# A change to a kernel

A Trainium2 kernel in Tile for eight cores. Each change is traced through the code before it is run; then its result is given, and at the end why.

## The inputs

From the reference program:

~~~python
D_MODEL = 1024
BATCH = 1
SEQ = 256
DEPTH = 2
N_HEADS = 16
QK_NOPE_DIM = 64
QK_ROPE_DIM = 32
QK_DIM = QK_NOPE_DIM + QK_ROPE_DIM
V_HEAD_DIM = 64
Q_LORA_RANK = 384
KV_LORA_RANK = 256
ROPE_THETA = 10000.0
Q_BLOCK = 128
HYENA_WIDTH = 1024
HYENA_ORDER = 2
SHORT_CONV_WIDTH = 3
FILTER_EMB_DIM = 33
FILTER_HIDDEN = 64
DECAY_TARGET = 1e-2
FAST_DECAY_PCT = 0.3
SLOW_DECAY_PCT = 1.5
N_EXPERTS = 16
EC_CAPACITY_FACTOR = 2
EXPERT_FF = 1408
N_BRANCHES = 2
RMS_EPS = 1e-6
COL_Q = 0
COL_KV = COL_Q + Q_LORA_RANK
COL_KROPE = COL_KV + KV_LORA_RANK
COL_HYENA = COL_KROPE + QK_ROPE_DIM
COL_GATE = COL_HYENA + (HYENA_ORDER + 1) * HYENA_WIDTH
IN_COLS = COL_GATE + N_BRANCHES * D_MODEL
kernel_name = "hybrid_mla_hyena_ec_moe_encoder"
~~~

The reference program's inputs, by name, type and shape, before any split over the cores:

~~~text
x: bfloat16 [1, 256, 1024]
norm1_w: bfloat16 [2, 1024]
w_in: bfloat16 [2, 1024, 5792]
q_a_norm_w: bfloat16 [2, 384]
w_q_b: bfloat16 [2, 384, 1536]
kv_a_norm_w: bfloat16 [2, 256]
w_kv_b: bfloat16 [2, 256, 2048]
q_norm_w: bfloat16 [2, 96]
k_norm_w: bfloat16 [2, 96]
short_conv_w: bfloat16 [2, 3, 3072]
short_conv_b: bfloat16 [2, 3072]
filt_w1: bfloat16 [2, 33, 64]
filt_b1: bfloat16 [2, 64]
filt_freq1: bfloat16 [2, 64]
filt_w2: bfloat16 [2, 64, 64]
filt_b2: bfloat16 [2, 64]
filt_freq2: bfloat16 [2, 64]
filt_w3: bfloat16 [2, 64, 2048]
filt_skip: bfloat16 [2, 2, 1024]
w_attn_branch: bfloat16 [2, 1024, 1024]
w_hyena_branch: bfloat16 [2, 1024, 1024]
w_out: bfloat16 [2, 1024, 1024]
norm2_w: bfloat16 [2, 1024]
router_w: bfloat16 [2, 1024, 16]
expert_w_gate: bfloat16 [2, 16, 1024, 1408]
expert_w_up: bfloat16 [2, 16, 1024, 1408]
expert_w_down: bfloat16 [2, 16, 1408, 1024]
~~~

## The kernel

This version passes the check below. Parts that the changes do not touch are left out, as marked.

~~~python
import math
from contextlib import ExitStack
import ml_dtypes
import numpy as np
import concourse.bass as bass
from concourse import mybir
BF = mybir.dt.bfloat16
F32 = mybir.dt.float32
F16 = mybir.dt.float16
ACT = mybir.ActivationFunctionType
ALU = mybir.AluOpType
AX = mybir.AxisListType
NCORE = 8
ALLC = ("core_a", "core_b", "hbm")
S, D, L = 256, 1024, 2
NLAT = 672
COL_HY, COL_GATE = 672, 3744
FF = 1408
NF = 384
EPS = 1e-6
NR = 8
UNIT = 11264
XS = 1.0 / 16.0
HS = 1.0 / 64.0
def input_shard_spec():
    return {
        "w_q_b": (None, None, ALLC),
        "w_kv_b": (None, None, ALLC),
        "filt_skip": (None, None, ALLC),
        "w_attn_branch": (None, None, ALLC),
        "w_hyena_branch": (None, None, ALLC),
        "w_out": (None, None, ALLC),
        "expert_w_gate": (None, ALLC, None, None),
        "expert_w_up": (None, ALLC, None, None),
        "expert_w_down": (None, ALLC, None, None),
    }
def _tables():
# ... lines 38 to 51 left out
    to = t + S // 2
# ... lines 53 to 68 left out
    M = np.where(t[None, :] < t[:, None], 1.0, -1.0)
    io = np.tile(2.0 * (np.arange(128) % 32) - 256.0, (128, 1))
    cf = np.concatenate([two(np.cos(an)), two(np.sin(an))], 1).astype(np.float32)
    cb = np.concatenate([eye, two(M), io], 1)
    tt = pos / S
# ... lines 74 to 81 left out
def kernel(tc, ins, outs):
    nc = tc.nc
    V, A, G, T, SY = nc.vector, nc.scalar, nc.gpsimd, nc.tensor, nc.sync
# ... lines 85 to 96 left out
    with ExitStack() as es:
        cst = es.enter_context(tc.sbuf_pool(name="cst", bufs=1))
        tiny = es.enter_context(tc.sbuf_pool(name="tiny", bufs=1))
        mp = es.enter_context(tc.sbuf_pool(name="mp", bufs=1))
        pools = {k: es.enter_context(tc.psum_pool(name=k, bufs=n)) for k, n in (("ps", 4), ("ph", 3), ("pf", 1))}
        def pst(shape, dt=F32, name="pst", pool="ps"):
            return pools[pool].tile(shape, dt, name=name, tag=pool)
        def at_(off, shape, dt, name):
            return mp.tile(shape, dt, name=name, tag=name, offset=off)
        O_XT, O_B1, O_B3, O_B4, O_B5, O_T = 0, 4096, 8192, 12288, 16384, 20480
        O_HS1, O_TB = 52256, 56352
        O_RING = O_TB + UNIT
        O_AW = O_RING + NR * UNIT
        O_F = O_RING + (NR - 1) * UNIT
        NOSYNC = mybir.DependencyInfo(mybir.DependencyClass.NoSync, mybir.DependencyReason.DATA)
        SYNC = mybir.DependencyInfo(mybir.DependencyClass.Sync, mybir.DependencyReason.DATA)
        feats = cst.tile([33, 256], F32, name="feats")
        G.dma_start(out=feats[:], in_=feats_d[:, :])
        fw1 = cst.tile([33, L, 64], BF, name="fw1")
        G.dma_start(out=fw1[:], in_=ins["filt_w1"].rearrange("l k n -> k l n"))
        fvb = cst.tile([128, 4], BF, name="fvb")
        cb = cst.tile([128, 768], BF, name="cb")
        A.dma_start(out=cb[:, 0:128], in_=cb_d[:, 0:128])
        x_sb = at_(O_B5, [128, 2, 1024], BF, "x_sb")
        SY.dma_start(out=x_sb[:], in_=ins["x"][0].rearrange("(n p) d -> p n d", p=128))
        n12 = cst.tile([128, 2, L, 8], BF, name="n12")
        A.dma_start(out=n12[:, 0], in_=ins["norm1_w"].rearrange("l (p c) -> p l c", c=8))
        ch = cst.tile([128, 1936], F16, name="ch")
# ... lines 125 to 127 left out
        ones = ch[:, 128:144]
        Fz16 = ch[:, 144:912].rearrange("p (n f) -> p n f", n=2)
        Gi16 = ch[:, 912:1936].rearrange("p (k t) -> p k t", k=4)
        cf = cst.tile([128, 192], F32, name="cf")
# ... lines 132 to 136 left out
        AWL = (
# ... lines 138 to 147 left out
        def load(after, **kw):
            i = SY.dma_start(**kw)
            if after is not None:
                tc.add_manual_dep(i.ins, after.ins.name, SYNC)
        def attn_load(l, names, after=None, qs=(0, 1, 2)):
            wi = ins["w_in"][l].rearrange("(p c) n -> p c n", c=8)
            off = (O_AW, O_RING)[l]
            for nm, shape in AWL:
                if l == 1 and nm == "wab":
                    off = O_AW + 2 * UNIT
                if nm in names:
                    t = aw[l][nm] if nm in aw[l] else at_(off, shape, BF, f"{nm}_{l}")
                    aw[l][nm] = t
                    if nm == "wlat":
                        for h in range(2):
                            load(after, out=t[:, 4 * h : 4 * h + 4], in_=wi[:, 4 * h : 4 * h + 4, 0:NLAT])
# ... lines 164 to 173 left out
        ring = [O_RING + i * UNIT for i in range(NR)]
        AW2 = [O_AW, O_AW + UNIT]
        slots = [ring + [O_TB] + AW2 + [O_B3], ring[3:8] + [O_TB] + AW2 + ring[0:3] + [O_B3]]
        mw = [[{}, {}], [{}, {}]]
        halved = {}
        def moe_load(l, us, after=None, halves=(0, 1)):
            for u in us:
                e, k = divmod(u, 6)
                off = slots[l][u]
                d = mw[l][e]
                nm = f"mw{l}_{u}"
                if k < 4:
                    key, kn = (("expert_w_gate", "wg"), ("expert_w_up", "wu"))[k // 2]
                    c0 = (k % 2) * 4
                    t = halved[nm] if nm in halved else at_(off, [128, 4, FF], BF, nm)
                    wv = ins[key][l, e].rearrange("(p c) n -> p c n", c=8)[:, c0 : c0 + 4]
                    if len(halves) == 2:
                        load(after, out=t[:], in_=wv)
                    else:
                        h = 2 * halves[0]
                        load(after, out=t[:, h : h + 2], in_=wv[:, h : h + 2])
                        halved[nm] = t
                    for i in range(4):
                        d[kn, c0 + i] = t[:, i]
                else:
                    h = k - 4
                    t = at_(off, [128, 11, 512], BF, nm)
                    load(after, out=t[:], in_=ins["expert_w_down"][l, e].rearrange("(p c) n -> p c n", c=11)[:, :, h * 512 : h * 512 + 512])
                    d["wd", h] = t
        attn_load(0, ["wlat"])
        for i, nm in enumerate(("filt_b1", "filt_freq1", "filt_b2", "filt_freq2")):
            SY.dma_start(out=fvb[:, i : i + 1], in_=ins[nm].rearrange("l (p u) -> (l p) u", u=1))
        nl = cst.tile([10, 128], BF, name="nl")
# ... lines 207 to 211 left out
        qkn = cst.tile([128, 2, L * 96], BF, name="qkn")
        SY.dma_start(out=qkn[:, 0], in_=ins["q_norm_w"].rearrange("l d -> (l d)").partition_broadcast(128))
        SY.dma_start(out=qkn[:, 1], in_=ins["k_norm_w"].rearrange("l d -> (l d)").partition_broadcast(128))
        scr = cst.tile([24, 128], BF, name="scr")
# ... lines 216 to 219 left out
        x_own_b = cst.tile([128, 2, 128], BF, name="x_own_b")
# ... lines 221 to 228 left out
        rwc = cst.tile([128, L, 128], BF, name="rwc")
# ... lines 230 to 233 left out
        fw2 = cst.tile([128, 64], BF, name="fw2")
        G.dma_start(out=fw2[:], in_=ins["filt_w2"].rearrange("l k n -> (l k) n"))
        fw3 = cst.tile([128, 2, 128], BF, name="fw3")
        G.dma_start(out=fw3[:], in_=ins["filt_w3"].rearrange("l k (o c) -> (l k) o c", o=2)[:, :, bass.ds(pid * 128, 128)])
        dec = cst.tile([128, 2, 128], F32, name="dec")
        G.dma_start(out=dec[:], in_=dec_d[bass.ds(pid, 1)].rearrange("o p n c -> (o p) n c"))
        skip = cst.tile([1, L, 2, 128], BF, name="skip")
        G.dma_start(out=skip[:], in_=ins["filt_skip"].rearrange("(u l) o c -> u l o c", u=1))
        FS = at_(O_F, [128, 5632], F16, "FS")
        def fs_(o, shape, dt=F32):
            n = int(np.prod(shape[1:])) * (2 if dt == F32 else 1)
            v = FS[0 : shape[0], o // 2 : o // 2 + n]
            if dt == F32:
                v = v.bitcast(F32)
            if len(shape) == 3:
                v = v.rearrange("p (a b) -> p a b", a=shape[1])
            return v
        Fh = fs_(0, [128, 2, 768], F16)
        G.dma_start(out=Fh.rearrange("p n f -> p (n f)"), in_=fh_d[:, :])
        moe_load(0, range(5))
        moe_load(0, (6,))
        def gather16(src, dst, pat="R (p c) t -> S (R p) c t"):
            with tc.collective(replica_groups=groups, shared_outs=[dst[:]], sems=1) as cc:
                (recv,) = cc.sems
                cc.remote_dma_broadcast_einops(dst[:], src[:], remote_sem=recv, repeat=pat, sizes={"p": 16})
                cc.wait_inc(recv, 16, acquire=[dst[:]])
        wn_ = [0]
        ev = [None]
        def warm(n, after, pool="pf"):
            w = pst([128, 256], name=f"warm{wn_[0]}", pool=pool)
            wn_[0] += 1
            for _ in range(n):
                i = T.matmul(w[:], lhsT=zt[:, 0:128], rhs=zt[:], start=True, stop=True)
                tc.add_manual_dep(i.ins, after.ins.name, NOSYNC)
            return i
        rs_n = [0]
        def tn(shape, name, dt=F32, bufs=2):
            return tiny.tile(shape, dt, name=f"{name}_{rs_n[0]}", tag=name, bufs=bufs)
        def rstd_of(parts, o):
            rs_n[0] += 1
            k = o.shape[1]
            v, hv, y = (tn([128, 8], nm)[:, 0:k] for nm in ("rsv", "rsh", "rsy"))
            ti = tn([128, 8], "rsi", I32)[:, 0:k]
            for sl, ssq_ap, n, eps in parts:
                V.tensor_scalar(out=v[:, sl], in0=ssq_ap, scalar1=1.0 / n, scalar2=eps, op0=ALU.mult, op1=ALU.add)
            V.tensor_scalar(out=ti, in0=v.bitcast(I32), scalar1=1, scalar2=None, op0=ALU.logical_shift_right)
            V.tensor_scalar(out=y.bitcast(I32), in0=ti, scalar1=-1.0, scalar2=float(0x5F375A86), op0=ALU.mult, op1=ALU.add)
            V.tensor_scalar(out=hv, in0=v, scalar1=-0.5, scalar2=None, op0=ALU.mult)
            for it in range(2):
                V.tensor_tensor(out=v, in0=y, in1=y, op=ALU.mult)
                V.tensor_tensor(out=v, in0=v, in1=hv, op=ALU.mult)
                V.scalar_tensor_tensor(out=(o if it == 1 else y), in0=v, scalar=1.5, in1=y, op0=ALU.add, op1=ALU.mult)
        ALLS = slice(None)
        def mlp(order, vorder):
            w1f, w2f, w3f = fs_(3072, [33, 128]), fs_(3584, [128, 128]), fs_(4096, [128, 256])
            v, kq, h1, h2 = (fs_(5120 + 1024 * i, [128, 256]) for i in range(4))
            cis = [V.tensor_copy(out=w1f, in_=fw1[:].rearrange("p l n -> p (l n)"))]
            fv = tiny.tile([128, 4], F32, name="fvf")
            cis.append(V.tensor_copy(out=fv[:], in_=fvb[:]))
            V.tensor_scalar(out=fv[:, 1::2], in0=fv[:, 1::2], scalar1=1.0 / (2 * math.pi), scalar2=None, op0=ALU.mult)
            V.memset(w2f, 0.0)
            for l in range(L):
                cw = V.tensor_copy(out=w2f[64 * l : 64 * l + 64, 64 * l : 64 * l + 64], in_=fw2[64 * l : 64 * l + 64, :])
                cis.append(cw)
            cis.append(V.tensor_copy(out=w3f, in_=fw3[:].rearrange("p o c -> p (o c)")))
            for ci in cis:
                tc.add_manual_dep(ci.ins, vorder.ins.name, NOSYNC)
            hin, wm, kk = feats[:], w1f, 33
            for i in range(2):
                p = pst([128, 256], name=f"mlp{i}", pool="pf")
                mi = T.matmul(p[:], lhsT=wm[:kk, :], rhs=hin[:kk, :], start=True, stop=True)
                tc.add_manual_dep(mi.ins, order[i].ins.name, NOSYNC)
                ci = V.tensor_scalar(out=v, in0=p[:], scalar1=fv[:, 2 * i : 2 * i + 1], scalar2=fv[:, 2 * i + 1 : 2 * i + 2], op0=ALU.add, op1=ALU.mult)
                tc.add_manual_dep(ci.ins, vorder.ins.name, NOSYNC)
                V.tensor_scalar(out=kq, in0=v, scalar1=12582912.0, scalar2=-12582912.0, op0=ALU.add, op1=ALU.add)
                V.tensor_tensor(out=v, in0=v, in1=kq, op=ALU.subtract)
                h = (h1, h2)[i]
                A.activation(out=h, in_=v, func=ACT.Sin, scale=6.283185)
                hin, wm, kk = h, w2f, 128
            return h2, w3f
        def filt_a(l, order, h2, w3f):
            hd = fs_(9216, [128, 2, 256])
            ha, rn, hb = fs_(5120, [128, 2, 256], F16), fs_(6144, [128, 256]), fs_(7168, [128, 2, 256], F16)
            p = pst([128, 2, 256], name=f"h3{l}", pool="pf")
            for n in range(2):
                mi = T.matmul(p[:, n, :], lhsT=h2[64 * l : 64 * l + 64, n * 128 : n * 128 + 128], rhs=w3f[64 * l : 64 * l + 64, :], start=True, stop=True)
                if n == 0:
                    tc.add_manual_dep(mi.ins, order.ins.name, NOSYNC)
            hi = V.tensor_tensor(
                out=hd.rearrange("p n (o c) -> p n o c", o=2),
                in0=p[:].rearrange("p n (o c) -> p n o c", o=2),
                in1=dec[:].unsqueeze(2).broadcast_to([128, 2, 2, 128]),
                op=ALU.mult,
            )
            A.activation(out=ha, in_=hd, func=ACT.Abs)
            pn = pst([128, 512], name=f"hn{l}", pool="pf")
            for n in range(2):
                T.matmul(pn[0:1, 256:512], lhsT=ones[:, 0:1], rhs=ha[:, n], start=(n == 0), stop=(n == 1))
            for o in range(2):
                for n in range(2):
                    pi = T.matmul(pn[:, o : o + 1], lhsT=ha[:, n, o * 128 : o * 128 + 128], rhs=ones[:, 0:1], start=(n == 0), stop=(n == 1))
            rnT = tiny.tile([128, 2], F32, name=f"rnT{l}")
            V.reciprocal(out=rnT[:], in_=pn[:, 0:2])
            V.tensor_tensor(out=rn[0:1], in0=pn[0:1, 256:512], in1=skip[:, l].rearrange("u o c -> u (o c)"), op=ALU.mult)
            V.tensor_tensor(out=hd[0:1, 1], in0=hd[0:1, 1], in1=rn[0:1], op=ALU.add)
            A.copy(out=hb, in_=hd)
            hst = at_((O_TB + 7168, O_HS1)[l], [96, 8, 256], F16, f"hs{l}")
            return hi, hst, rnT, hb, pi
        def filt_b(l, fA, ms, order):
            for m in ms:
                p = pst([96, 2, 256], name=f"hs{l}{m}", pool="pf")
                for m2 in range(2):
                    for n in range(2):
                        mi = T.matmul(p[:, m2], lhsT=Fh[:, n, (2 * m + m2) * 96 : (2 * m + m2 + 1) * 96], rhs=fA[3][:, n], start=(n == 0), stop=(n == 1))
                        tc.add_manual_dep(mi.ins, order.ins.name, NOSYNC)
                A.copy(out=fA[1][:, 2 * m : 2 * m + 2, :], in_=p[:])
        zt = cst.tile([128, 256], BF, name="zt")
        zi = V.memset(zt[:], 0.0)
        dum = tiny.tile([1, 2], F32, name="dum")
        A.activation(out=dum[:, 0:1], in_=zt[0:1, 0:1], func=ACT.Square)
        w0 = pst([128, 256], name="warm_start", pool="pf")
        for _ in range(14):
            T.matmul(w0[:], lhsT=zt[:, 0:128], rhs=zt[:], start=True, stop=True)
        xT = at_(O_XT, [128, 8, 256], BF, "xT_in")
        for h in range(2):
# ... lines 359 to 364 left out
            else:
                A.copy(out=xT[:, 4:8], in_=p[:])
        sc_ps = pst([128, 24], BF, name="sc_ps", pool="ph")
        scw = cst.tile([128, 8, 3], F32, name="scw")
        lan = cst.tile([128, 10], F32, name="lan")
        warm(18, xt_i, "ph")
        n1f = tiny.tile([128, L, 8], F32, name="n1f")
        V.tensor_copy(out=n1f[:], in_=n12[:, 0])
        n2f = n12[:, 1]
        def norm_stats(xT, nm, eps, off, order=None):
            sq = at_(off, [128, 8, 256], BF, f"sq{nm}")
            if nm == "a0":
                G.tensor_tensor(out=sq[:], in0=xT[:], in1=xT[:], op=ALU.mult)
            else:
                A.activation(out=sq[:, 0:3], in_=xT[:, 0:3], func=ACT.Square)
                V.tensor_tensor(out=sq[:, 3:8], in0=xT[:, 3:8], in1=xT[:, 3:8], op=ALU.mult)
            p = pst([128, 2], name=f"ssq{nm}")
            for tt in range(2):
                for c in range(8):
                    si = T.matmul(p[:, tt : tt + 1], lhsT=sq[:, c, tt * 128 : tt * 128 + 128], rhs=ones[:, 0:1], start=(c == 0), stop=(c == 7))
                    if order is not None:
                        tc.add_manual_dep(si.ins, order.ins.name, NOSYNC)
            s = tiny.tile([128, 2], F32, name=f"s{nm}")
            rstd_of([(ALLS, p[:], D, eps)], s[:])
            return s
        flt = [None, None]
        x_own = cst.tile([128, 256], F32, name="x_own")
        rwn = cst.tile([128, L, 8, 18], F16, name="rwn")
        for l in range(L):
            a = aw[l]
            hp = l == 0
            DT = F32 if hp else F16
            idt = identf if hp else ident
            xw = at_(O_B1, [128, 8, 256], F16, f"xw{l}")
            for c in range(8):
                if hp or c % 3 == 2:
                    xi = A.activation(out=xw[:, c], in_=xT[:, c], func=ACT.Copy, scale=n1f[:, l, c : c + 1])
                else:
                    xi = V.tensor_scalar(out=xw[:, c], in0=xT[:, c], scalar1=n1f[:, l, c : c + 1], scalar2=None, op0=ALU.mult)
            xws = [xw]
            if hp:
                xl = at_(O_B4, [128, 8, 256], F16, f"xl{l}")
                for c in range(8):
                    xl_i = V.scalar_tensor_tensor(out=xl[:, c], in0=xT[:, c], scalar=n1f[:, l, c : c + 1], in1=xw[:, c], op0=ALU.mult, op1=ALU.subtract)
                xws.append(xl)
            np_ = len(xws)
            if not hp:
                s1 = norm_stats(xT, f"a{l}", EPS * XS * XS, O_B3)
            if l == 0:
                nl_ps = pst([128, 10], BF, name="nl_ps", pool="ph")
                nli = T.transpose(nl_ps[:], nl[:], identb[0:10, 0:10])
                tc.add_manual_dep(nli.ins, xt_i.ins.name, NOSYNC)
                ci = V.tensor_copy(out=lan[:], in_=nl_ps[:])
                tc.add_manual_dep(ci.ins, xl_i.ins.name, NOSYNC)
            lsl = [pst([128, 256], name=f"lat{l}{m}", pool=("ps", "ph")[m // 3])[:] for m in range(5)]
            lat_is = []
            for m in range(5):
                for c in range(8):
                    for i, xx in enumerate(xws):
                        lat_i = T.matmul(lsl[m], lhsT=a["wlat"][:, c, m * 128 : m * 128 + 128], rhs=xx[:, c], start=(c == 0 and i == 0), stop=(c == 7 and i == np_ - 1))
                lat_is.append(lat_i)
            if l == 0:
                mlp_out = mlp((lat_is[0], lat_is[2]), xl_i)
                s1 = norm_stats(xT, f"a{l}", EPS, O_B3, lat_is[0])
            kr_ps = pst([128, 2, 32], name=f"kr{l}")
            for tt in range(2):
                for c in range(8):
                    for i, xx in enumerate(xws):
                        T.matmul(kr_ps[:, tt], lhsT=xx[:, c, tt * 128 : tt * 128 + 128], rhs=a["wlat"][:, c, 640:672], start=(c == 0 and i == 0), stop=(c == 7 and i == np_ - 1))
            latw = tiny.tile([128, 5], F32, name=f"latw{l}")
            V.tensor_copy(out=latw[:, 0:3], in_=lan[:, 3 * l : 3 * l + 3])
            V.tensor_copy(out=latw[:, 3:5], in_=lan[:, 6 + 2 * l : 8 + 2 * l])
            lat = at_(O_T, [128, 5, 256], F16, f"latb{l}")
            lsq = at_(O_T + 5120, [128, 5, 256], BF, f"lsq{l}")
            lats = [lat]
            if hp:
                latl = at_(O_T + 2560, [128, 5, 256], F16, f"latl{l}")
                lats.append(latl)
            for m in range(5):
                lq_i = A.activation(out=lsq[:, m], in_=lsl[m], func=ACT.Square)
                V.tensor_scalar(out=lat[:, m], in0=lsl[m], scalar1=latw[:, m : m + 1], scalar2=None, op0=ALU.mult)
                if hp:
                    ll_i = V.scalar_tensor_tensor(out=latl[:, m], in0=lsl[m], scalar=latw[:, m : m + 1], in1=lat[:, m], op0=ALU.mult, op1=ALU.subtract)
            if hp:
                ci = A.activation(out=dum[:, 1:2], in_=zt[0:1, 0:1], func=ACT.Exp)
                tc.add_manual_dep(ci.ins, lq_i.ins.name, NOSYNC)
            ss2 = pst([128, 2, 2], name=f"ss2{l}")
            for j, (m0, m1) in enumerate(((0, 3), (3, 5))):
                for tt in range(2):
                    for m in range(m0, m1):
                        T.matmul(ss2[:, j, tt : tt + 1], lhsT=lsq[:, m, tt * 128 : tt * 128 + 128], rhs=ones[:, 0:1], start=(m == m0), stop=(m == m1 - 1))
            s1q = tiny.tile([128, 2], F32, name=f"s1q{l}")
            V.tensor_tensor(out=s1q[:], in0=s1[:], in1=s1[:], op=ALU.mult)
            sA = tiny.tile([128, 2, 2], F32, name=f"sA{l}")
            t2 = tiny.tile([128, 2, 2], F32, name=f"t2{l}")
            s1bc = s1[:].unsqueeze(1).broadcast_to([128, 2, 2])
            V.tensor_tensor(out=t2[:], in0=ss2[:], in1=s1q[:].unsqueeze(1).broadcast_to([128, 2, 2]), op=ALU.mult)
            rstd_of([(slice(0, 2), t2[:, 0], 384, EPS), (slice(2, 4), t2[:, 1], 256, EPS)], sA[:].rearrange("p j n -> p (j n)"))
            V.tensor_tensor(out=sA[:], in0=sA[:], in1=s1bc, op=ALU.mult)
            q_ps = pst([128, 2, 192], name=f"q{l}")
            for tt in range(2):
                for m in range(3):
                    for i, ll in enumerate(lats):
                        T.matmul(q_ps[:, tt], lhsT=ll[:, m, tt * 128 : tt * 128 + 128], rhs=a["wqb"][:, m], start=(m == 0 and i == 0), stop=(m == 2 and i == np_ - 1))
            kv_ps = pst([128, 2, 2, 128], name=f"kv{l}")
            for tt in range(2):
                for m in range(2):
                    for i, ll in enumerate(lats):
                        kv_i = T.matmul(kv_ps[:, tt].rearrange("p h c -> p (h c)"), lhsT=ll[:, 3 + m, tt * 128 : tt * 128 + 128], rhs=a["wkvb"][:, m], start=(m == 0 and i == 0), stop=(m == 1 and i == np_ - 1))
            if l == 0:
                fA = filt_a(0, lat_is[4], *mlp_out)
                filt_b(0, fA, range(4), lat_is[4])
                flt[0] = fA[1:]
            O_H = O_T + 16384
            s1x = at_(O_H + 7200, [128, 2, 128], F32, f"s1x{l}")
            V.tensor_copy(out=s1x[:], in_=s1[:].unsqueeze(2).broadcast_to([128, 2, 128]))
            sp = pst([128, 256], name=f"s1b{l}", pool="ph")
            for tt in range(2):
                T.transpose(sp[:, tt * 128 : tt * 128 + 128], s1x[:, tt], identf)
            S1B = at_(O_H + 6176, [128, 256], F32, f"S1B{l}")
            A.copy(out=S1B[:], in_=sp[:])
            uP = at_(O_H, [128, 3, 258], DT, f"uP{l}")
            V.tensor_scalar(out=uP[:, :, 0::257], in0=S1B[:, 0:6].rearrange("p (q e) -> p q e", q=3), scalar1=0.0, scalar2=None, op0=ALU.mult)
            uc01 = at_(O_H + 3104, [128, 2, 256], DT, f"uc{l}")
            uc2 = at_(O_H + (5152 if hp else 4128), [128, 256], DT, f"ucg{l}")
            uc = [uc01[:, 0], uc01[:, 1], uc2[:]]
            scwf = tiny.tile([128, 4, 3], F32, name=f"scwf{l}")
            if l == 0:
                ci = T.transpose(sc_ps[:], scr[:], identb[0:24, 0:24])
                tc.add_manual_dep(ci.ins, kv_i.ins.name, NOSYNC)
                ci = V.tensor_copy(out=scw[:], in_=sc_ps[:].rearrange("p (q e) -> p e q", q=3))
                tc.add_manual_dep(ci.ins, ll_i.ins.name, NOSYNC)
            for ci in (
                V.tensor_copy(out=scwf[:, 0:3], in_=scw[:, 3 * l : 3 * l + 3]),
                V.tensor_copy(out=scwf[:, 3], in_=scw[:, 6 + l]),
            ):
                tc.add_manual_dep(ci.ins, ll_i.ins.name, NOSYNC)
# ... lines 502 to 504 left out
            for q in range(3):
                p = pst([128, 256], name=f"u{l}{q}", pool="ph")
                for c in range(8):
                    for i, xx in enumerate(xws):
                        ui = T.matmul(p[:], lhsT=a["why"][:, c, q], rhs=xx[:, c], start=(c == 0 and i == 0), stop=(c == 7 and i == np_ - 1))
                ut_i = V.tensor_tensor(out=uP[:, q, 1:257], in0=p[:], in1=S1B[:], op=ALU.mult)
                A.activation(out=uc[q], in_=uP[:, q, 1:257], func=ACT.Identity, scale=scwf[:, 1, q : q + 1], bias=scwf[:, 3, q : q + 1])
                V.scalar_tensor_tensor(out=uc[q], in0=uP[:, q, 0:256], scalar=scwf[:, 0, q : q + 1], in1=uc[q], op0=ALU.mult, op1=ALU.add)
                V.scalar_tensor_tensor(out=uc[q], in0=uP[:, q, 2:258], scalar=scwf[:, 2, q : q + 1], in1=uc[q], op0=ALU.mult, op1=ALU.add)
            def conv():
                for q in range(2):
                    utq = pst([128, 2, 128], DT, name=f"ut{l}{q}", pool="ph")
                    for tt in range(2):
                        T.transpose(utq[:, tt], uc[q][:, tt * 128 : tt * 128 + 128], idt)
                    A.copy(out=ucT[:, :, q], in_=utq[:])
                Fz, Gi = (Fz32, Gi32) if hp else (Fz16, Gi16)
                z = ucT[:, :, 0]
                zfs, ybs = [], []
                for n in range(2):
                    zall = []
                    zp = pst([96, 4, 128], name=f"zf{l}{n}", pool="ph")
                    for m in range(4):
                        for tt in range(2):
                            zfi = T.matmul(zp[:, m], lhsT=Fz[:, tt, m * 96 : m * 96 + 96], rhs=z[:, tt], start=(tt == 0), stop=(tt == 1))
                            zall.append(zfi)
                    zfs.append(zfi)
                    if n == 1:
                        zfs.append(zall)
                    H = flt[l][0][:, :, n * 128 : n * 128 + 128]
                    m1 = at_(O_H + 3104, [96, 4, 128], DT, f"m1{l}{n}")
# ... lines 535 to 538 left out
                    ys = [m1, m2]
                    if hp:
                        yb = at_(O_H + 9248, [96, 4, 128], DT, f"yb{l}{n}")
                        ybs.append(V.tensor_tensor(out=yb[:], in0=m1[:], in1=m2[:], op=ALU.add))
                        ys = [yb]
                    if n == 1:
                        yp = pst([128, 256], name=f"yi{l}{n}", pool="ph")
                        for k, yy in enumerate(ys):
                            for m in range(4):
                                yi_ = T.matmul(yp[:], lhsT=yy[:, m], rhs=Gi[0:96, m], start=(k == 0 and m == 0), stop=(k == len(ys) - 1 and m == 3))
                        return V.tensor_tensor(out=ah16[:, 1], in0=yp[:], in1=uc[2], op=ALU.mult), yi_, zfs, ybs
                    yp = pst([128, 2, 128], name=f"yi{l}{n}", pool="ph")
                    yps = [yp[:, tt] for tt in range(2)]
                    if not hp:
                        yq = pst([128, 2, 128], name=f"yj{l}{n}", pool="ph")
                        yps[1] = yq[:, 1]
                    for k, yy in enumerate(ys):
                        for tt in range(2):
                            for m in range(4):
                                T.matmul(yps[tt], lhsT=Gi[0:96, m, tt * 128 : tt * 128 + 128], rhs=yy[:, m], start=(k == 0 and m == 0), stop=(k == len(ys) - 1 and m == 3))
                    z = at_(O_H + 11296, [128, 2, 128], DT, f"z{l}{n}")
                    if hp:
                        V.tensor_tensor(out=z[:], in0=yp[:], in1=ucT[:, :, 1], op=ALU.mult)
                    else:
                        for tt in range(2):
                            V.tensor_tensor(out=z[:, tt], in0=yps[tt], in1=ucT[:, tt, 1], op=ALU.mult)
            def attention():
# ... lines 566 to 569 left out
                r8 = tiny.tile([128, 8], F32, name=f"r8{l}")
                for tt in range(2):
                    A.activation(out=qk[:, tt, 0:2].rearrange("p h c -> p (h c)"), in_=q_ps[:, tt], func=ACT.Copy, scale=sA[:, 0, tt : tt + 1])
                    V.tensor_scalar(out=qk[:, tt, 2:4, 0:64], in0=kv_ps[:, tt, :, 0:64], scalar1=sA[:, 1, tt : tt + 1], scalar2=None, op0=ALU.mult)
                    V.tensor_scalar(out=qk[:, tt, 2:4, 64:96], in0=kr_ps[:, tt].unsqueeze(1).broadcast_to([128, 2, 32]), scalar1=s1[:, tt : tt + 1], scalar2=None, op0=ALU.mult)
                for tt in range(2):
                    A.activation(out=qks[:, 4 * tt : 4 * tt + 4], in_=qkf[:, 4 * tt : 4 * tt + 4], func=ACT.Square)
                    V.tensor_reduce(out=r8[:, 4 * tt : 4 * tt + 4], in_=qks[:, 4 * tt : 4 * tt + 4], axis=AX.X, op=ALU.add)
                for tt in range(2):
                    A.activation(out=vv[:, tt], in_=kv_ps[:, tt, :, 64:128], func=ACT.Copy, scale=sA[:, 1, tt : tt + 1])
                rstd_of([(ALLS, r8[:], 96, EPS)], r8[:])
                scale = 96 ** -0.5
                for j in range(2):
                    sl = qk[:, :, 2 * j : 2 * j + 2]
                    wv = qkn[:, j, l * 96 : l * 96 + 96].unsqueeze(1).unsqueeze(1).broadcast_to([128, 2, 2, 96])
                    if j == 0:
                        for tt in range(2):
                            V.scalar_tensor_tensor(out=sl[:, tt], in0=sl[:, tt], scalar=scale, in1=wv[:, tt], op0=ALU.mult, op1=ALU.mult)
                    else:
                        G.tensor_tensor(out=sl, in0=sl, in1=wv, op=ALU.mult)
# ... lines 590 to 600 left out
                qkbs = [qkb]
                if hp:
                    qkl = at_(O_T, [128, 2, 4, 96], F16, f"qkl{l}")
                    qkbs.append(qkl)
                r8v = r8[:].rearrange("p (n h) -> p n h", n=2)
                for j in range(2):
                    hsl = slice(2 * j, 2 * j + 2)
                    rb = r8v[:, :, hsl].unsqueeze(3).broadcast_to([128, 2, 2, 96])
                    V.tensor_tensor(out=qk[:, :, hsl] if hp else qkb[:, :, hsl], in0=qk[:, :, hsl], in1=rb, op=ALU.mult)
                    if hp:
                        A.copy(out=qkb[:, :, hsl], in_=qk[:, :, hsl])
                        V.tensor_tensor(out=qkl[:, :, hsl], in0=qk[:, :, hsl], in1=qkb[:, :, hsl], op=ALU.subtract)
                qkTs = []
                for i, qsrc in enumerate(qkbs):
                    qkT = at_((O_T + 5120, O_T + 10752)[i], [96, 4, 256], F16, f"qkTs{l}{i}")
                    for jj in range(2):
                        qkT_ps = pst([96, 2, 256], F16, name=f"qkT{l}{i}{jj}")
                        for j in range(2):
                            for tt in range(2):
                                ti = T.transpose(qkT_ps[:, j, tt * 128 : tt * 128 + 128], qsrc[:, tt, 2 * jj + j], ident)
                                if i == 0 and jj == 0 and j == 0 and tt == 0:
                                    tc.add_manual_dep(ti.ins, ui.ins.name, NOSYNC)
                        if jj == 0:
                            A.copy(out=qkT[:, 0:2], in_=qkT_ps[:])
                        else:
                            V.tensor_copy(out=qkT[:, 2:4], in_=qkT_ps[:])
                    qkTs.append(qkT)
                combos = [(0, 0)] if not hp else [(0, 0), (0, 1), (1, 0)]
                atn = at_(O_T + 15360, [128, 2, 128], F16, f"at{l}")
                rs = tiny.tile([128, 2, 2], F32, name=f"rs{l}")
                scs = []
                for h in range(2):
                    sc = pst([128, 2, 256], name=f"sc{l}{h}")
                    for tt in range(2):
                        for i, (iq, ik) in enumerate(combos):
                            scl = T.matmul(sc[:, tt], lhsT=qkTs[iq][:, h, tt * 128 : tt * 128 + 128], rhs=qkTs[ik][:, 2 + h], start=(i == 0), stop=(i == len(combos) - 1))
                    scs.append(sc)
                pes = []
                for h in range(2):
                    sc = scs[h]
                    nb = tiny.tile([128, 2], F32, name=f"nb{l}{h}")
                    V.tensor_reduce(out=nb[:], in_=sc[:], axis=AX.X, op=ALU.max, negate=True)
                    pe = at_(O_T + 7680 + 1024 * h, [128, 2, 256], F16, f"pe{l}{h}")
                    sm = tiny.tile([128, 2], F32, name=f"sm{l}{h}")
                    for tt in range(2):
                        A.activation(out=pe[:, tt], in_=sc[:, tt], func=ACT.Exp, bias=nb[:, tt : tt + 1], accum_out=sm[:, tt : tt + 1])
                    V.reciprocal(out=rs[:, h], in_=sm[:])
                    pes.append(pe)
                for h in range(2):
                    pT_ps = pst([128, 2, 256], F16, name=f"pT{l}{h}")
# ... lines 651 to 661 left out
                for tt in range(2):
                    ti = T.transpose(at_ps[:, tt * 128 : tt * 128 + 128], atn[:, tt], ident)
                return V.tensor_copy(out=ah16[:, 0], in_=at_ps[:]), ti, scl
            if l == 0:
                ev[0], lt2, zfl, ybl = conv()
                at_i, lt, scl = attention()
                for ci in zfl[2]:
                    tc.add_manual_dep(ci.ins, scl.ins.name, NOSYNC)
# ... lines 670 to 674 left out
            for q in range(2):
                for c in range(8):
                    for i, xx in enumerate(xws):
                        gi = T.matmul(g_ps[:, q], lhsT=a["wgt"][:, c, q], rhs=xx[:, c], start=(c == 0 and i == 0), stop=(c == 7 and i == np_ - 1))
                        if hp:
                            tc.add_manual_dep(gi.ins, zfl[q].ins.name, NOSYNC)
            thi = V.tensor_tensor(out=th[:], in0=g_ps[:], in1=S1B[:].unsqueeze(1).broadcast_to([128, 2, 256]), op=ALU.mult)
            if hp:
                tc.add_manual_dep(thi.ins, ev[0].ins.name, NOSYNC)
            A.activation(out=th[:], in_=th[:], func=ACT.Tanh, scale=0.5)
            ahT = at_(O_B3, [128, 8, 2, 256], F16, f"ahT{l}")
            gather16(ah16, ahT, "R (p c) b t -> S (R p) c b t")
            if l == 0:
                fA = filt_a(1, lt, *mlp_out)
                tc.add_manual_dep(fA[0].ins, at_i.ins.name, NOSYNC)
                moe_load(0, (5,), fA[0])
                warm(14, fA[4])
                xop = pst([128, 256], BF, name="xop", pool="ph")
                for tt in range(2):
                    ci = T.transpose(xop[:, tt * 128 : tt * 128 + 128], x_own_b[:, tt], identb)
                    tc.add_manual_dep(ci.ins, ui.ins.name, NOSYNC)
                for ci in (
                    V.tensor_scalar(out=x_own[:], in0=xop[:], scalar1=XS, scalar2=None, op0=ALU.mult),
                    V.tensor_tensor(out=rwn[:, :, :, 2:18], in0=rw, in1=n2f.unsqueeze(3).broadcast_to([128, L, 8, 16]), op=ALU.mult),
                    V.tensor_copy(out=rwn[:, :, :, 0:2], in_=rwn[:, :, :, bass.ds(pid * 2 + 2, 2)]),
                ):
                    tc.add_manual_dep(ci.ins, ut_i.ins.name, NOSYNC)
            else:
                moe_load(1, (5,), ev[0])
                warm(14, lt)
            mg = at_(O_H + 7200, [128, 2, 256], F32, f"mg{l}")
            for b, wn in enumerate(("wab", "whb")):
                br = pst([128, 256], name=f"br{l}{b}", pool=("ps", "ph")[b])
                for c in range(8):
                    bi = T.matmul(br[:], lhsT=a[wn][:, c], rhs=ahT[:, c, b], start=(c == 0), stop=(c == 7))
                V.scalar_tensor_tensor(out=mg[:, b], in0=th[:, b], scalar=1.0, in1=br[:], op0=ALU.add, op1=ALU.mult)
            mgb = at_(O_H + 9248, [128, 256], F16, f"mgb{l}")
            ev[0] = V.tensor_tensor(out=mgb[:], in0=mg[:, 0], in1=mg[:, 1], op=ALU.add)
            mT = at_(O_B5, [128, 8, 256], F16, f"mT{l}")
            gather16(mgb, mT)
            if l == 0:
                moe_load(0, (8,), ev[0], (0,))
                filt_b(1, fA, range(2), bi)
                warm(8, bi)
            else:
                moe_load(1, (6,), ev[0], (0,))
                warm(14, bi)
            wop = pst([128, 256], name=f"wo{l}")
            for c in range(8):
# ... lines 724 to 728 left out
            if l == 0:
                moe_load(0, (8,), ev[0], (1,))
                filt_b(1, fA, range(2, 4), wi_)
                flt[1] = fA[1:]
                moe_load(0, (7, 9, 10, 11), ev[0])
                warm(8, wi_)
            else:
                moe_load(1, (6,), ev[0], (1,))
                moe_load(1, (7, 8, 9, 10, 11), ev[0])
                warm(18, wi_)
            V.scalar_tensor_tensor(out=x_own[:], in0=wop[:], scalar=0.5 * XS, in1=x_own[:], op0=ALU.mult, op1=ALU.add)
            O_M = O_T
# ... lines 741 to 745 left out
            lg = tiny.tile([128, 2, 18], F32, name=f"lgs{l}")
            V.tensor_tensor(out=lg[:], in0=lg_ps[:], in1=s2[:].unsqueeze(2).broadcast_to([128, 2, 18]), op=ALU.mult)
            nm = tiny.tile([128, 2], F32, name=f"nm{l}")
            V.tensor_reduce(out=nm[:], in_=lg[:, :, 2:18], axis=AX.X, op=ALU.max, negate=True)
            for tt in range(2):
                ex = A.activation(out=lg[:, tt], in_=lg[:, tt], func=ACT.Exp, bias=nm[:, tt : tt + 1])
            sme = tiny.tile([128, 2], F32, name=f"sme{l}")
            V.tensor_reduce(out=sme[:], in_=lg[:, :, 2:18], axis=AX.X, op=ALU.add)
            V.reciprocal(out=sme[:], in_=sme[:])
            af = tiny.tile([128, 2, 2], F32, name=f"af{l}")
# ... lines 756 to 758 left out
            afh = tiny.tile([128, 2, 2], F16, name=f"afh{l}")
            V.tensor_copy(out=afh[:], in_=af[:])
            xn = at_(O_M, [128, 2, 8, 128], F16, f"xn{l}")
            for tt in range(2):
                p = pst([128, 8, 128], F16, name=f"xnp{l}{tt}", pool="ph")
                for c in range(8):
                    xi_ = T.transpose(p[:, c], xT[:, c, tt * 128 : tt * 128 + 128], ident)
                xe = A.activation(out=xn[:, tt], in_=p[:], func=ACT.Copy, scale=s2[:, tt : tt + 1])
                tc.add_manual_dep(xe.ins, ex.ins.name, NOSYNC)
            wl = warm(14, xi_, "ph")
            ars = [pst([128, 2, 256], name=f"ar{l}{k}", pool=("ps", "pf")[k]) for k in range(2)]
            for e in range(2):
                for ar in ars:
                    for tt in range(2):
                        ai = T.transpose(ar[:, e, tt * 128 : tt * 128 + 128], afb[:, tt * 2 + e], identf)
                        tc.add_manual_dep(ai.ins, wl.ins.name, NOSYNC)
            warm(6, ai, "ph")
            rk = tiny.tile([128, 2, 4], F32, name=f"rk{l}")
            jk = at_(O_M + 22528, [128, 256], F32, f"jk{l}")
            jk2 = at_(O_M + 30720, [128, 256], BF, f"jk2{l}")
            P4 = at_(O_M + 23552, [128, 2, 64], F16, f"P4{l}")
            PG = at_(O_M + 26624, [128, 2, 2, 128], F16, f"PG{l}")
            for e in range(2):
                for tt in range(2):
                    i = e * 2 + tt
                    A.activation(out=jk2[:], in_=ars[0][:, e], func=ACT.Sign, scale=-1.0, bias=af[:, tt, e : e + 1], accum_out=rk[:, 0, i : i + 1])
                    V.scalar_tensor_tensor(out=jk[:], in0=ars[1][:, e], scalar=af[:, tt, e : e + 1], in1=Mt[:, tt], op0=ALU.is_equal, op1=ALU.mult, accum_out=rk[:, 1, i : i + 1])
                for tt in range(2):
# ... lines 787 to 791 left out
            for e in range(2):
# ... lines 793 to 797 left out
                V.tensor_tensor(out=xs[:], in0=xs_ps[:], in1=n2f[:, l].unsqueeze(2).broadcast_to([128, 8, 32]), op=ALU.mult)
                xss.append(xs)
            gt_ps = pst([128, 2], name=f"gt{l}")
            for e in range(2):
                for tt in range(2):
                    T.matmul(gt_ps[:, e : e + 1], lhsT=PG[:, tt, e], rhs=afh[:, tt, e : e + 1], start=(tt == 0), stop=(tt == 1))
            gt = tiny.tile([128, 2], F32, name=f"gts{l}")
# ... lines 805 to 810 left out
            PT = at_(O_M + 4096, [64, 8, 256], F16, f"PT{l}")
            osb = at_(O_M + 12288, [64, 8, 128], F16, f"osb{l}")
            hts = []
            for e in range(2):
                m = mw[l][e]
                pl = ("ph", "ps")[e]
                gp = pst([128, 352], name=f"gp{l}{e}", pool=pl)
                up = pst([128, 352], name=f"up{l}{e}", pool=pl)
# ... lines 819 to 822 left out
                if e == 0:
                    if l == 0:
                        attn_load(1, ("wlat",))
                tg = at_((O_M, O_M + 1408)[e], [128, 352], F32, f"tg{l}{e}")
                A.activation(out=tg[:], in_=gp[:], func=ACT.Tanh, scale=0.5)
# ... lines 828 to 871 left out
        for tt in range(2):
# ... lines 873 to 884 left out
~~~

## The check

Each version is built for the chip and then run in the instruction-level simulator with its race detector on. The run must end, and the outputs must be finite and agree with the reference within bounds. A version can fail by a data race, a semaphore race, a deadlock, NaN or inf, wrong values, a read of memory that it has not written, or a refusal by the build. The simulator fills memory that was never written with NaN and refuses most reads of bytes that still belong to an earlier tile. Tile gives a tile its slot at its first write; tiles of one tag take their slots in the order in which the code first writes them, while other ready work may be reordered; a deadlock over slots is found when the kernel is built. The race detector takes semaphore waits and drains, with what follows from them, as order. Queue order serves between TensorE's matmuls and transposes, except in the row-tile case below; on another engine it does not order a compute instruction's write after an earlier compute instruction's read, whatever the distance. It also counts as data races, when nothing orders them, two engines on one PSUM bank and 32-partition quadrant, reads included; two matmuls from different row tiles of one tiling mode into one bank and quadrant; and two Pool instructions in which different Q7 cores both read or both write the same 16 partitions, the cores being counted from each operand's start partition. A wait on an engine's compute instruction covers its earlier compute instructions. Most reads of SBUF or PSUM bytes last written under another tensor's name are refused, padding included.

## Change 1, to the kernel above

~~~diff
--- before.py
+++ after.py
@@ -284,7 +284,8 @@
                 V.tensor_tensor(out=v, in0=v, in1=hv, op=ALU.mult)
                 V.scalar_tensor_tensor(out=(o if it == 1 else y), in0=v, scalar=1.5, in1=y, op0=ALU.add, op1=ALU.mult)
         ALLS = slice(None)
-        def mlp(order, vorder):
+        def mlp(vorder):
+            mis = []
             w1f, w2f, w3f = fs_(3072, [33, 128]), fs_(3584, [128, 128]), fs_(4096, [128, 256])
             v, kq, h1, h2 = (fs_(5120 + 1024 * i, [128, 256]) for i in range(4))
             cis = [V.tensor_copy(out=w1f, in_=fw1[:].rearrange("p l n -> p (l n)"))]
@@ -302,23 +303,24 @@
             for i in range(2):
                 p = pst([128, 256], name=f"mlp{i}", pool="pf")
                 mi = T.matmul(p[:], lhsT=wm[:kk, :], rhs=hin[:kk, :], start=True, stop=True)
-                tc.add_manual_dep(mi.ins, order[i].ins.name, NOSYNC)
+                mis.append(mi)
                 ci = V.tensor_scalar(out=v, in0=p[:], scalar1=fv[:, 2 * i : 2 * i + 1], scalar2=fv[:, 2 * i + 1 : 2 * i + 2], op0=ALU.add, op1=ALU.mult)
                 tc.add_manual_dep(ci.ins, vorder.ins.name, NOSYNC)
                 V.tensor_scalar(out=kq, in0=v, scalar1=12582912.0, scalar2=-12582912.0, op0=ALU.add, op1=ALU.add)
                 V.tensor_tensor(out=v, in0=v, in1=kq, op=ALU.subtract)
                 h = (h1, h2)[i]
-                A.activation(out=h, in_=v, func=ACT.Sin, scale=6.283185)
+                sin_i = A.activation(out=h, in_=v, func=ACT.Sin, scale=6.283185)
                 hin, wm, kk = h, w2f, 128
-            return h2, w3f
+            return (h2, w3f), mis, sin_i
         def filt_a(l, order, h2, w3f):
             hd = fs_(9216, [128, 2, 256])
+            h3i, hni = [], []
             ha, rn, hb = fs_(5120, [128, 2, 256], F16), fs_(6144, [128, 256]), fs_(7168, [128, 2, 256], F16)
             p = pst([128, 2, 256], name=f"h3{l}", pool="pf")
             for n in range(2):
                 mi = T.matmul(p[:, n, :], lhsT=h2[64 * l : 64 * l + 64, n * 128 : n * 128 + 128], rhs=w3f[64 * l : 64 * l + 64, :], start=True, stop=True)
-                if n == 0:
-                    tc.add_manual_dep(mi.ins, order.ins.name, NOSYNC)
+                h3i.append(mi)
+                tc.add_manual_dep(mi.ins, order.ins.name, NOSYNC)
             hi = V.tensor_tensor(
                 out=hd.rearrange("p n (o c) -> p n o c", o=2),
                 in0=p[:].rearrange("p n (o c) -> p n o c", o=2),
@@ -328,7 +330,8 @@
             A.activation(out=ha, in_=hd, func=ACT.Abs)
             pn = pst([128, 512], name=f"hn{l}", pool="pf")
             for n in range(2):
-                T.matmul(pn[0:1, 256:512], lhsT=ones[:, 0:1], rhs=ha[:, n], start=(n == 0), stop=(n == 1))
+                hn_ = T.matmul(pn[0:1, 256:512], lhsT=ones[:, 0:1], rhs=ha[:, n], start=(n == 0), stop=(n == 1))
+                hni.append(hn_)
             for o in range(2):
                 for n in range(2):
                     pi = T.matmul(pn[:, o : o + 1], lhsT=ha[:, n, o * 128 : o * 128 + 128], rhs=ones[:, 0:1], start=(n == 0), stop=(n == 1))
@@ -338,7 +341,7 @@
             V.tensor_tensor(out=hd[0:1, 1], in0=hd[0:1, 1], in1=rn[0:1], op=ALU.add)
             A.copy(out=hb, in_=hd)
             hst = at_((O_TB + 7168, O_HS1)[l], [96, 8, 256], F16, f"hs{l}")
-            return hi, hst, rnT, hb, pi
+            return hi, hst, rnT, hb, pi, h3i, hni
         def filt_b(l, fA, ms, order):
             for m in ms:
                 p = pst([96, 2, 256], name=f"hs{l}{m}", pool="pf")
@@ -416,21 +419,28 @@
                 tc.add_manual_dep(nli.ins, xt_i.ins.name, NOSYNC)
                 ci = V.tensor_copy(out=lan[:], in_=nl_ps[:])
                 tc.add_manual_dep(ci.ins, xl_i.ins.name, NOSYNC)
+            if l == 0:
+                mlp_out, mlp_is, sin_i = mlp(xl_i)
             lsl = [pst([128, 256], name=f"lat{l}{m}", pool=("ps", "ph")[m // 3])[:] for m in range(5)]
             lat_is = []
             for m in range(5):
                 for c in range(8):
                     for i, xx in enumerate(xws):
                         lat_i = T.matmul(lsl[m], lhsT=a["wlat"][:, c, m * 128 : m * 128 + 128], rhs=xx[:, c], start=(c == 0 and i == 0), stop=(c == 7 and i == np_ - 1))
+                        if hp and m in (2, 4):
+                            tc.add_manual_dep(lat_i.ins, mlp_is[m // 2 - 1].ins.name, NOSYNC)
                 lat_is.append(lat_i)
             if l == 0:
-                mlp_out = mlp((lat_is[0], lat_is[2]), xl_i)
+                tc.add_manual_dep(mlp_is[0].ins, lat_is[1].ins.name, NOSYNC)
+                tc.add_manual_dep(mlp_is[1].ins, lat_is[3].ins.name, NOSYNC)
                 s1 = norm_stats(xT, f"a{l}", EPS, O_B3, lat_is[0])
+            krs = []
             kr_ps = pst([128, 2, 32], name=f"kr{l}")
             for tt in range(2):
                 for c in range(8):
                     for i, xx in enumerate(xws):
-                        T.matmul(kr_ps[:, tt], lhsT=xx[:, c, tt * 128 : tt * 128 + 128], rhs=a["wlat"][:, c, 640:672], start=(c == 0 and i == 0), stop=(c == 7 and i == np_ - 1))
+                        kri = T.matmul(kr_ps[:, tt], lhsT=xx[:, c, tt * 128 : tt * 128 + 128], rhs=a["wlat"][:, c, 640:672], start=(c == 0 and i == 0), stop=(c == 7 and i == np_ - 1))
+                        krs.append(kri)
             latw = tiny.tile([128, 5], F32, name=f"latw{l}")
             V.tensor_copy(out=latw[:, 0:3], in_=lan[:, 3 * l : 3 * l + 3])
             V.tensor_copy(out=latw[:, 3:5], in_=lan[:, 6 + 2 * l : 8 + 2 * l])
@@ -447,6 +457,7 @@
                     ll_i = V.scalar_tensor_tensor(out=latl[:, m], in0=lsl[m], scalar=latw[:, m : m + 1], in1=lat[:, m], op0=ALU.mult, op1=ALU.subtract)
             if hp:
                 ci = A.activation(out=dum[:, 1:2], in_=zt[0:1, 0:1], func=ACT.Exp)
+                tc.add_manual_dep(ci.ins, sin_i.ins.name, NOSYNC)
                 tc.add_manual_dep(ci.ins, lq_i.ins.name, NOSYNC)
             ss2 = pst([128, 2, 2], name=f"ss2{l}")
             for j, (m0, m1) in enumerate(((0, 3), (3, 5))):
@@ -473,7 +484,9 @@
                         kv_i = T.matmul(kv_ps[:, tt].rearrange("p h c -> p (h c)"), lhsT=ll[:, 3 + m, tt * 128 : tt * 128 + 128], rhs=a["wkvb"][:, m], start=(m == 0 and i == 0), stop=(m == 1 and i == np_ - 1))
             if l == 0:
                 fA = filt_a(0, lat_is[4], *mlp_out)
-                filt_b(0, fA, range(4), lat_is[4])
+                for ci in krs:
+                    tc.add_manual_dep(ci.ins, fA[5][1].ins.name, NOSYNC)
+                filt_b(0, fA, range(4), kv_i)
                 flt[0] = fA[1:]
             O_H = O_T + 16384
             s1x = at_(O_H + 7200, [128, 2, 128], F32, f"s1x{l}")
@@ -688,7 +701,10 @@
                 fA = filt_a(1, lt, *mlp_out)
                 tc.add_manual_dep(fA[0].ins, at_i.ins.name, NOSYNC)
                 moe_load(0, (5,), fA[0])
-                warm(14, fA[4])
+                wi1 = warm(7, fA[5][1])
+                for ci in fA[6]:
+                    tc.add_manual_dep(ci.ins, wi1.ins.name, NOSYNC)
+                warm(4, fA[4])
                 xop = pst([128, 256], BF, name="xop", pool="ph")
                 for tt in range(2):
                     ci = T.transpose(xop[:, tt * 128 : tt * 128 + 128], x_own_b[:, tt], identb)
@@ -698,7 +714,7 @@
                     V.tensor_tensor(out=rwn[:, :, :, 2:18], in0=rw, in1=n2f.unsqueeze(3).broadcast_to([128, L, 8, 16]), op=ALU.mult),
                     V.tensor_copy(out=rwn[:, :, :, 0:2], in_=rwn[:, :, :, bass.ds(pid * 2 + 2, 2)]),
                 ):
-                    tc.add_manual_dep(ci.ins, ut_i.ins.name, NOSYNC)
+                    tc.add_manual_dep(ci.ins, fA[0].ins.name, NOSYNC)
             else:
                 moe_load(1, (5,), ev[0])
                 warm(14, lt)
~~~

### Trace

1. Hunks in order.
 - `mlp` loses its order argument, collects its two matmuls in `mis` (tag `pf`) and returns the second Sin.
 - `filt_a` collects `h3i` and `hni`, puts the `order` edge on both h3 matmuls (tag `pf`) and returns two more items.
 - `mlp(xl_i)` is now traced before the `lat` matmuls. Groups m=2 and m=4 get edges on `mlp_is[0]` and `mlp_is[1]`, and those get edges on `lat_is[1]` and `lat_is[3]`.
 - The `kr` matmuls (tag `ps`) are collected and get an edge on layer 0's second h3 matmul.
 - The dummy Exp gets an edge on `sin_i`.
 - `filt_b(0, ...)` is ordered behind `kv_i` in place of `lat_is[4]`.
 - After `filt_a(1, ...)`, `warm(14, fA[4])` becomes `warm(7, fA[5][1])`, edges from `fA[6]` to that warm's last matmul, and `warm(4, fA[4])`.
 - Three VectorE ops (`x_own`, `rwn`) move their edge from `ut_i` to `fA[0]`.

2. Moved `mlp`: does anything read unwritten bytes? It reads `fw1`, `fvb`, `fw2`, `fw3` and `feats`, all filled by DMAs traced much earlier. `w1f`, `w2f`, `w3f` are written in `mlp` itself; `V.memset(w2f, 0.0)` precedes the two diagonal copies. Its `pf` order stays `warm_start`, `mlp0`, `mlp1`. No byte is read early.

3. Do the `lat`/`mlp` edges close a cycle? The index `m // 2 - 1` gives 0 for m=2 and 1 for m=4. The chain is lat0, lat1, then mlp0; mlp0 frees lat2. mlp1 waits for lat3 and for `h1`, the first Sin's output; lat4 waits for mlp1.
 lat3 has no edge on `mlp`. The mlp tiles use `pf`, while lat uses `ps` for m=0..2 and `ph` for m=3,4, so no shared slot ties them back. mlp1's slot needs only the reader of mlp0, a `V.tensor_scalar` that waits for `xl_i`. The chain is acyclic. In layer 1, `hp` is false, so `mlp_is` is not touched.

4. Do these edges split an accumulation group? Every one of the 16 matmuls of m=2 and m=4 carries the edge, and each m has its own tile and bank. The groups stay whole.

5. `kr` behind h3 of layer 0: `ps` has 4 slots, and its first writes run lat0, lat1, lat2, ssq, kr, ss2, q, kv. `kr` needs one earlier tile released, for example lat0 after its Square and its two VectorE reads; none of those needs `kr`.
 h3 of layer 0 needs `h2` (second Sin, from mlp1), `w3f`, the `pf` slot after mlp1, and `lat_is[4]`. None of these is `kr`, ss2, q or kv. Tracing `kr` before the instruction it depends on is the same kind of edge as the existing `zfl[2]` edges on `scl`. No cycle here.

6. `filt_b(0, fA, range(4), kv_i)`: the hs0 tiles in `pf` wait for kv. kv waits on `lats`, `wkvb` and its `ps` slot, not on any `pf` tile that follows h3. `hn0` is freed by `V.reciprocal` and the `rn` multiply, which need `ha`, `ones` and `skip`. It runs through.

7. Dummy Exp after `sin_i` and `lq_i`: `sin_i` comes from mlp1, `lq_i` from lat4. Neither waits for the Exp. Closed.

8. Now the second warm. The definition is `def warm(n, after, pool="pf")`, and the call is `wi1 = warm(7, fA[5][1])`, so the tile's pool is `pf`. The pools line gives `("pf", 1)`: one slot. `pst` sets `tag=pool`, so every `pf` tile shares that slot.
 First writes in `pf`, in code order around this point: `h31` (h3 matmuls), then `hn1` (`pn`, first written by `hn_` with n=0), then the warm tile of `wi1`, then the tile of `warm(4, fA[4])`, later `hs10`.

9. Question: can the warm tile get the slot before `pn`? That is the order the new edges call for: `for ci in fA[6]: tc.add_manual_dep(ci.ins, wi1.ins.name, NOSYNC)` puts both `hn_` matmuls behind the seventh warm matmul. A slot is given at first write, but tiles of one tag are first written in the order in which the code writes them. `filt_a(1, ...)` has written `pn` in code before `warm` is called, so `pn` takes the slot first and the warm tile must wait for its release.

10. What releases `pn`? All its accessors: two `hn_` matmuls, four `pi` matmuls, `V.reciprocal(out=rnT[:], in_=pn[:, 0:2])`, and the multiply that reads `pn[0:1, 256:512]`. The two `hn_` matmuls wait for `wi1`. `wi1` writes the warm tile, which waits for the slot that `pn` holds or is next to hold.
 So hn_ waits for wi1, wi1 waits for the release of pn, and that release waits for hn_. A NOSYNC edge emits no semaphore wait, yet it still binds the order in which the two are scheduled.

11. Could the `pi` matmuls make `pn`'s first write and loosen this? Even if they took the slot for `pn`, the release still needs `hn_`. A different slot does not exist, since `pf` has one buffer and the call names no other pool. The removed `warm(14, fA[4])` also used `pf`, but no accessor of `pn` waited on it, so it simply followed the release. The cycle is new.

12. Remaining places. `warm(4, fA[4])` follows the first warm in `pf` and adds no further edge. The `rwn` and `x_own` ops wait for `fA[0]`, which waits for `at_i`; attention is partly left out, but its printed lines read neither `rwn` nor `x_own`. Later `fA` uses are `fA[1]`, `fA[3]` and `fA[1:]`, with `flt[l][0]` still the `hst` tile, so the longer tuple keeps its indices.

13. Weighing: the layer-0 edges trace through without a cycle. The first warm after `filt_a(1, ...)` closes one over the single `pf` slot, on every schedule and independent of data. A slot cycle is found while the kernel is being built, before any value is computed. The forecast is a deadlock at build.

Verdict before the run: it deadlocks (chance of passing: 4 in 100).

### Result

The version deadlocked.

~~~text
concourse.bass_interp.DeadlockException: Deadlock detected!
Tile wlat_1_1290 (needed by I-1291, InstDMACopy from kernel.py::149) is waiting for a slot of tag 'wlat_1' (without tag= or offset=, a tile's tag is its name) of pool 'mp' (bufs=1); live tiles on the bytes of that tag's free slots: mw0_0_192.
Tile mw0_7_1015 (needed by I-1016, InstDMACopy from kernel.py::149) is waiting for a slot of tag 'mw0_7' (without tag= or offset=, a tile's tag is its name) of pool 'mp' (bufs=1); live tiles on the bytes of that tag's free slots: FS_190.
If tiles on the same bytes must be live at the same time, give one of them other bytes, for example with offset= or a larger ring window.
Core 0, ins I-902, InstMatmult from kernel.py::333 deadlocked waiting for instruction I-923, InstMatmult from kernel.py::266 to start in instruction I-902
Core 0, ins I-903, InstMatmult from kernel.py::333 deadlocked waiting for instruction I-923, InstMatmult from kernel.py::266 to start in instruction I-903
Core 0, ins I-903, InstMatmult from kernel.py::333 deadlocked waiting for instruction I-902, InstMatmult from kernel.py::333 to start in instruction I-903
Core 0, ins I-904, InstMatmult from kernel.py::337 deadlocked waiting for instruction I-903, InstMatmult from kernel.py::333 to start in instruction I-904
Core 0, ins I-905, InstMatmult from kernel.py::337 deadlocked waiting for instruction I-904, InstMatmult from kernel.py::337 to start in instruction I-905
Core 0, ins I-905, InstMatmult from kernel.py::337 deadlocked waiting for instruction I-903, InstMatmult from kernel.py::333 to start in instruction I-905
Core 0, ins I-906, InstMatmult from kernel.py::337 deadlocked waiting for instruction I-905, InstMatmult from kernel.py::337 to start in instruction I-906
Core 0, ins I-907, InstMatmult from kernel.py::337 deadlocked waiting for instruction I-905, InstMatmult from kernels/tile_own_7
~~~

## Trying a fix

Steps 8 to 11 found it: I-902 and I-903 (line 333) are the `hn_` matmuls, held behind I-923 (line 266), the `wi1` warm, which needs the `pf` slot of `pn`. The repair needs another slot for that warm; `ph` has three.

~~~diff
--- before.py
+++ after.py
@@ -702,5 +702,5 @@
                 tc.add_manual_dep(fA[0].ins, at_i.ins.name, NOSYNC)
                 moe_load(0, (5,), fA[0])
-                wi1 = warm(7, fA[5][1])
+                wi1 = warm(7, fA[5][1], "ph")
                 for ci in fA[6]:
                     tc.add_manual_dep(ci.ins, wi1.ins.name, NOSYNC)
~~~

The seven matmuls then need only `h31` and a `ph` slot, and the printed `ph` tiles before them are released without `hn_`, so `pn` can be written, read and released. The second warm follows it in `pf`. The new risk is `ph` order: `xop` and `br01` now queue behind this tile, and the left-out lines may place `g_ps` or `at_ps` there. Neither likely waits for `pn`. A second fault in layer 0 could still appear. Chance of passing: 88 in 100.

The patched version passed the check.

The run confirms that moving the `wi1` tile to `ph` lets the kernel build and pass. It does not test the layer-0 hunks singly, and the patched version was not run on a chip. The patch cures the fault and keeps every edge, giving up a `ph` slot for seven matmuls. The forecast's words on `g_ps` and `at_ps` guess at left-out lines. Writing the warm between `h31` and `pn` in code is another possible mend, which was not run.

## Why change 1 failed

By the check, tiles of one tag are first written in code order; Tile frees a slot only after every access of the tile that holds it. With one buffer, an access of the earlier tile that must wait for a write of a later tile of the tag can therefore never be ordered. Before the change, `warm(14, fA[4])` followed `pn` in `pf`, and its edge ran the same way as the slot order.

On a chip. The build stops while the instructions are being ordered, so no program exists and nothing reaches a chip.

The trace in hindsight. The forecast of a deadlock at build was right, and steps 8 to 10 decided it. The message confirms the edge from `hn_` to the warm; the slot link rests on the code and on the patched version, which changes the warm tile's pool alone.

Step 12 is false where it says `warm(4, fA[4])` "adds no further edge": `warm` puts a NOSYNC edge on `fA[4]` on each of its four matmuls. These edges run forward and do not alter the verdict.

The patched version keeps the layer-0 edges of steps 3 to 7 and builds, so together they close no cycle. Step 12's word on attention rested on partly left-out lines.

To carry over. When a change orders any access of a tile behind another instruction, check the tag of each tile that this instruction uses or depends on: if both share a single-buffer tag and the other tile comes later in code, the slot closes a cycle. With more buffers it does so if the held access is the earlier tile's first write, since tiles of one tag are first written in code order, or if no slot can be freed for the later tile without the held access.
